# A change to a kernel

A Trainium2 kernel in Tile. Each change is traced through the code before it is run; then its result is given, and at the end why.

## The inputs

From the reference program:

~~~python
D_MODEL = 2048
BATCH = 1
SEQ = 1024
DEPTH = 2
D_MIX = D_MODEL
EPS = 1e-6
SWA_HEAD_DIM = 64
SWA_HEADS = D_MIX // 2 // SWA_HEAD_DIM
SWA_KV_HEADS = 4
SWA_GROUP = SWA_HEADS // SWA_KV_HEADS
SWA_WIDTH = SWA_HEADS * SWA_HEAD_DIM
SWA_KV_WIDTH = SWA_KV_HEADS * SWA_HEAD_DIM
WINDOW = 128
ROT_DIM = SWA_HEAD_DIM // 4
ROPE_THETA = 500000.0
SG_WIDTH = D_MIX // 4
SG_GROUPS = 8
SG_GROUP_DIM = SG_WIDTH // SG_GROUPS
SG_CHUNK = 128
GLA_HEADS = 4
GLA_WIDTH = D_MIX // 4
GLA_DV = GLA_WIDTH // GLA_HEADS
GLA_DK = GLA_DV // 2
GLA_KEY_WIDTH = GLA_HEADS * GLA_DK
GLA_GATE_RANK = 16
GLA_GATE_TAU = 16.0
GLA_CHUNK = 64
IN_SIZES = (SWA_WIDTH, SWA_KV_WIDTH, SWA_KV_WIDTH,
            SG_WIDTH, SG_WIDTH,
            GLA_KEY_WIDTH, GLA_KEY_WIDTH, GLA_WIDTH,
            GLA_GATE_RANK,
            D_MIX)
IN_PROJ_WIDTH = SWA_WIDTH + 2 * SWA_KV_WIDTH + 2 * SG_WIDTH + 2 * GLA_KEY_WIDTH + GLA_WIDTH + GLA_GATE_RANK + D_MIX
_drawn_inputs = setup_inputs
def setup_inputs(seed: int = 0) -> dict:
    key = jax.random.key(seed)
    ks = jax.random.split(key, 17)
    nrm = jax.random.normal
    f32 = jnp.float32
    x = nrm(ks[0], (BATCH, SEQ, D_MODEL), f32)
    c = nrm(ks[1], (BATCH, D_MODEL), f32)
    positions = jax.random.randint(ks[2], (BATCH, 1), 0, 4096, dtype=jnp.int32) + jnp.arange(SEQ, dtype=jnp.int32)[None, :]
    w_mod = nrm(ks[3], (DEPTH, D_MODEL, 3 * D_MODEL), f32) * (0.5 * D_MODEL ** -0.5)
    b_mod = 0.01 * nrm(ks[4], (DEPTH, 3 * D_MODEL), f32)
    g_pre = 1.0 + 0.05 * nrm(ks[5], (DEPTH, D_MODEL), f32)
    g_post = 1.0 + 0.05 * nrm(ks[6], (DEPTH, D_MODEL), f32)
    w_in = nrm(ks[7], (DEPTH, D_MODEL, IN_PROJ_WIDTH), f32) * (D_MODEL ** -0.5)
    w_out = nrm(ks[8], (DEPTH, D_MIX, D_MODEL), f32) * (D_MIX ** -0.5)
    swa_sinks = 0.5 * nrm(ks[9], (DEPTH, SWA_HEADS), f32)
    sg_w = nrm(ks[10], (DEPTH, SG_GROUPS, SG_CHUNK, SG_CHUNK), f32) * (SG_CHUNK ** -0.5)
    sg_b = 1.0 + 0.1 * nrm(ks[11], (DEPTH, SG_GROUPS, SG_CHUNK), f32)
    sg_ln_g = 1.0 + 0.05 * nrm(ks[12], (DEPTH, SG_WIDTH), f32)
    sg_ln_b = 0.02 * nrm(ks[13], (DEPTH, SG_WIDTH), f32)
    gla_w_gate_up = nrm(ks[14], (DEPTH, GLA_GATE_RANK, GLA_KEY_WIDTH), f32) * (GLA_GATE_RANK ** -0.5)
    gla_b_gate = 0.1 * nrm(ks[15], (DEPTH, GLA_KEY_WIDTH), f32)
    gla_norm_g = 1.0 + 0.05 * nrm(ks[16], (DEPTH, GLA_DV), f32)
    return {'x': x, 'c': c, 'positions': positions, 'w_mod': w_mod, 'b_mod': b_mod,
            'g_pre': g_pre, 'g_post': g_post, 'w_in': w_in, 'w_out': w_out, 'swa_sinks': swa_sinks,
            'sg_w': sg_w, 'sg_b': sg_b, 'sg_ln_g': sg_ln_g, 'sg_ln_b': sg_ln_b,
            'gla_w_gate_up': gla_w_gate_up, 'gla_b_gate': gla_b_gate, 'gla_norm_g': gla_norm_g}
def setup_inputs(seed=0):
    import zlib
    import numpy as np
    out = dict(_drawn_inputs(seed))
    spreads = {}
    factors = {'b_mod': 3.028,
     'g_post': 2.672,
     'swa_sinks': 8.0,
     'sg_b': 2.753,
     'sg_ln_g': 7.894,
     'sg_ln_b': 33.546,
     'gla_b_gate': 3.668,
     'gla_norm_g': 3.72}
    for name, (base, spread) in spreads.items():
        noise = np.random.default_rng([zlib.crc32(name.encode()), seed]).standard_normal(out[name].shape)
        drawn = base * np.exp(spread * noise) if base else spread * noise
        out[name] = __import__('jax').numpy.asarray(drawn.astype(out[name].dtype))
    for name, factor in factors.items():
        out[name] = (out[name] * factor).astype(out[name].dtype)
    return out
~~~

## The kernel

This version passes the check below. Parts that the changes do not touch are left out, as marked.

~~~python
from collections import deque
from contextlib import ExitStack
import concourse.bass as bass
import concourse.tile as tile
from concourse import mybir
from concourse.masks import make_identity
from concourse._compat import with_exitstack
F32 = mybir.dt.float32
F32R = mybir.dt.float32r
BF16 = mybir.dt.bfloat16
I32 = mybir.dt.int32
U8 = mybir.dt.uint8
AF = mybir.ActivationFunctionType
ALU = mybir.AluOpType
AX = mybir.AxisListType
PSUM = bass.MemoryType.PSUM
DRAM = bass.MemoryType.DRAM
P = 128
D = 2048
SEQ = 1024
DEPTH = 2
NH = 2
H = SEQ // NH
NT = H // P
NK = D // P
KC = 2
EPS = 1e-6
GROUPS = ("kcq", "q0", "cv", "q1", "zc", "sv", "su", "zb", "za0", "za1")
LAG = {"s": (3, 4), "e": 14, "t": (3, 5)}
GELU_C = 0.7978845608028654
CAP = -640.0
PRIO = 300
WM0 = 9
@with_exitstack
def hybrid_kernel(ctx: ExitStack, tc: tile.TileContext, a, y_out):
    nc = tc.nc
    const = ctx.enter_context(tc.tile_pool(name="const", bufs=1))
    dram = ctx.enter_context(tc.tile_pool(name="dram", bufs=1, space=DRAM))
    act_p = ctx.enter_context(tc.tile_pool(name="act", bufs=16))
    wraw_p = ctx.enter_context(tc.tile_pool(name="wraw", bufs=2))
    whl_p = ctx.enter_context(tc.tile_pool(name="whl", bufs=3))
    t2_p = ctx.enter_context(tc.tile_pool(name="t2", bufs=4))
    sm = ctx.enter_context(tc.tile_pool(name="sm", bufs=2))
    pj = ctx.enter_context(tc.tile_pool(name="pj", bufs=6, space=PSUM))
    mx = ctx.enter_context(tc.tile_pool(name="mx", bufs=2, space=PSUM))
    pools = {}
    V, S, G, PE = nc.vector, nc.scalar, nc.gpsimd, nc.tensor
    def load(out, in_):
        nc.sync.dma_start(out=out, in_=in_)
    def urgent():
        return tc.high_priority(offset=PRIO)
    clock = [0]
    lanes = {}
    def start(name, gen):
        lanes.setdefault(name, [deque(), None, 0])[0].append(gen)
    def step(lane):
        if lane[1] is None:
            if not lane[0]:
                return False
            lane[1] = lane[0].popleft()
        try:
            lane[2] = clock[0] + next(lane[1])
        except StopIteration:
            lane[1] = None
            lane[2] = clock[0]
        return True
    def tick():
        clock[0] += 1
        for lane in lanes.values():
            while (lane[1] is not None or lane[0]) and lane[2] <= clock[0]:
                step(lane)
    def drain(name, until=lambda: False):
        lane = lanes.get(name)
        while lane is not None and not until() and step(lane):
            pass
    def hold(shape=(P, 512), dt=F32):
        return pools["hold"].tile(list(shape), dt, tag="hold", name="hold")
    def t2(shape=(P, 512), dt=F32):
        return t2_p.tile(list(shape), dt, tag="t2", name="t2")
    def junk_tile():
        return sm.tile([P, 512], BF16, tag="junk", name="junk", bufs=1)
    def io_tile():
        return pools["q"].tile([P, 512], F32, tag="q", name="q")
    def mxt():
        return mx.tile([P, 512], F32, tag="mx", name="mx")
    def pjt():
        return pj.tile([P, 512], F32, tag="pj", name="pj")
    def col(n, name):
        return sm.tile([P, n], F32, tag=name, name=name)
    ident = const.tile([P, P], F32, name="ident")
    make_identity(nc, ident)
    ones = const.tile([P, P], F32, name="ones")
    V.memset(ones, 1.0)
    amask = const.tile([P, 2, P], F32, name="amask")
    pmask = const.tile([P, P], U8, name="pmask")
    gmask = const.tile([P, 3, P], U8, name="gmask")
    fcol = const.tile([P, 2], F32, name="fcol")
    load(fcol, a["k_fcol"])
    def rsqrt(out, src, n):
        i = sm.tile([P, n], I32, tag="rq_i", name="rq_i")
        V.tensor_scalar(i, src.bitcast(I32), 1, None, ALU.logical_shift_right)
        V.tensor_scalar(i, i, -1.0, 1597463007.0, ALU.mult, ALU.add)
        yv = i.bitcast(F32)
        for it in range(3):
            w = sm.tile([P, n], F32, tag="rq_w", name="rq_w")
            V.tensor_tensor(w, yv, yv, ALU.mult)
            V.scalar_tensor_tensor(w, w, -0.5, src, ALU.mult, ALU.mult)
            dst = out if it == 2 else sm.tile([P, n], F32, tag="rq_y", name="rq_y")
            V.scalar_tensor_tensor(dst, w, 1.5, yv, ALU.add, ALU.mult)
            yv = dst
    craw = const.tile([P, NK], F32, name="craw")
    load(craw, a["c"])
    sc = const.tile([P, NK], F32, name="sc")
    S.activation(sc, craw, AF.Tanh, scale=0.5)
    V.scalar_tensor_tensor(sc, sc, 1.0, craw, ALU.add, ALU.mult)
    V.tensor_scalar(sc, sc, 0.5, None, ALU.mult)
    cs_d = [[dram.tile([P, H], F32, name=f"cs{h}_{k}") for k in range(2)] for h in range(NH)]
    def rope_tables(h):
        two_pi = 6.283185307179586
        c1 = 6.28125
        c2 = 0.00193500518798828125
        c3 = two_pi - c1 - c2
        magic = 12582912.0
        ang = t2((P, H))
        pi_ = ang.bitcast(I32)
        load(pi_, a["positions"][0:1, h * H:(h + 1) * H].broadcast_to([P, H]))
        V.tensor_copy(ang, pi_)
        V.tensor_scalar(ang, ang, fcol[:, 0:1], None, ALU.mult)
        yield 2
        for k in range(2):
            n = t2((P, H))
            V.tensor_scalar(n, ang, 1.0 / two_pi, 0.25 if k == 0 else 0.0, ALU.mult, ALU.add)
            V.tensor_scalar(n, n, magic, None, ALU.add)
            V.tensor_scalar(n, n, magic, None, ALU.subtract)
            yield 2
            r = t2((P, H))
            V.scalar_tensor_tensor(r, n, -c1, ang, ALU.mult, ALU.add)
            V.scalar_tensor_tensor(r, n, -c2, r, ALU.mult, ALU.add)
            V.scalar_tensor_tensor(r, n, -c3, r, ALU.mult, ALU.add)
            yield 2
            if k == 0:
                V.tensor_scalar(r, r, two_pi / 4, None, ALU.add)
            V.tensor_scalar(r, r, 3.1415925, -3.1415925, ALU.min, ALU.max)
            if k == 1:
                V.tensor_scalar(r, r, fcol[:, 1:2], None, ALU.mult)
            yield 3
            S.activation(r, r, AF.Sin)
            load(cs_d[h][k], r)
            yield 3
    acol = [const.tile([P, NK], F32, name=f"acol{l}") for l in range(DEPTH)]
    bcol = [const.tile([P, NK], F32, name=f"bcol{l}") for l in range(DEPTH)]
    mb = [const.tile([P, 2, NK], F32, name=f"mb{l}") for l in range(DEPTH)]
    gpc = [const.tile([P, NK], F32, name=f"gpc{l}") for l in range(DEPTH)]
    gate_d = [[dram.tile([P, 512], F32, name=f"gate{l}_{n}") for n in range(4)] for l in range(DEPTH)]
    def mod_columns(l, c, acc, partials):
        tp = mxt()
        if partials == P:
            for s in range(4):
                PE.matmul(tp[:, s:s + 1], lhsT=acc[:, s * P:(s + 1) * P], rhs=ones[:, 0:1], start=True, stop=True)
            m = tp[:, 0:4]
        else:
            for s in range(4):
                PE.transpose(tp[:, s * P:(s + 1) * P], acc[:, s * P:(s + 1) * P], ident)
            m = col(4, "mod_m")
            V.tensor_reduce(m, tp.rearrange("p (s r i) -> p s r i", s=4, i=32)[:, :, :, 0], AX.X, ALU.add)
        m = m.rearrange("p (k s) -> p k s", k=2)
        j = slice(2 * c, 2 * c + 2)
        V.tensor_tensor(bcol[l][:, j], m[:, :, 0], mb[l][:, 0, j], ALU.add)
        t = col(2, "mod_t")
        V.tensor_tensor(t, m[:, :, 1], mb[l][:, 1, j], ALU.add)
        V.scalar_tensor_tensor(acol[l][:, j], t, 1.0, gpc[l][:, j], ALU.add, ALU.mult)
    done = set()
    def mod_chunk(l, c):
        acc = pools["ma"].tile([P, 512], F32, tag="ma", name="ma")
        ws = []
        def fetch(k):
            w = pools["wm"].tile([P, 512], F32, tag="wm", name="wm")
            load(w, a["w_mod"][l, c, :, k])
            ws.append(w)
# ... lines 180 to 191 left out
        else:
# ... lines 193 to 200 left out
            V.tensor_tensor(acc, acc, gp, ALU.mult)
            load(gate_d[l][n], acc)
        done.add((l, c))
        yield 2
    rstd = {}
    xsrc = {}
    x1_d = [[dram.tile([4, P, NT, P], F32, name=f"x1_{h}_{n}") for n in range(4)] for h in range(NH)]
    def x_tile(l, h, j):
        return a["x"][h, j] if l == 0 else x1_d[h][j // 4][j % 4]
    def x_row(l, h, n, t):
        src = a["x"][h, 4 * n:4 * n + 4] if l == 0 else x1_d[h][n]
        return src[:, :, t].rearrange("j p c -> p j c")
    def x_stats(h, tile_of):
        ss = sm.tile([P, NT, NK], F32, tag="xss", name="xss", bufs=1)
        for j in range(NK):
            xt = tile_of()
            load(xt, x_tile(0, h, j))
            for t in range(NT):
                junk = junk_tile()
                S.activation(junk[:, 0:P], xt[:, t], AF.Square, accum_out=ss[:, t, j:j + 1])
            yield 4
        finish_stats(0, h, ss)
    def finish_stats(l, h, ss):
        tot = col(NT, "xtot")
        V.tensor_reduce(tot, ss, AX.X, ALU.add)
        V.tensor_scalar(tot, tot, 1.0 / D, EPS, ALU.mult, ALU.add)
        r = const.tile([P, NT], F32, name=f"rstd{l}_{h}")
        rsqrt(r, tot, NT)
        rstd[l, h] = r
    def split(v):
        s = act_p.tile([P, 2, 512], F32R, tag="act", name="act")
        S.copy(s[:, 0], v)
        V.tensor_tensor(s[:, 1], v, s[:, 0].bitcast(F32), ALU.subtract)
        return s
    def h_scale(l, h, xt, eng=V):
        eng.tensor_tensor(xt, xt, rstd[l, h].unsqueeze(2).broadcast_to([P, NT, P]), ALU.mult)
    def h_fill(l, h, j, xt):
        pt = mxt()
        for t in range(NT):
            PE.transpose(pt[:, t * P:(t + 1) * P], xt[:, t], ident)
        v = t2()
        V.tensor_scalar(v, pt, acol[l][:, j:j + 1], bcol[l][:, j:j + 1], ALU.mult, ALU.add)
        return split(v)
    def h_filler_x(h, slots):
        xs = []
        def fetch():
            if len(xs) < NK:
                xt = io_tile()
                load(xt, a["x_f"][len(xs)])
                xs.append(xt)
        for _ in range(3):
            fetch()
        r = hold()
        with urgent():
            diag = t2((P, NT, P))
            for t in range(NT):
                V.tensor_scalar(diag[:, t], ident, rstd[0, h][:, t:t + 1], None, ALU.mult)
            ps = mxt()
            PE.matmul(ps, lhsT=ones, rhs=diag.rearrange("p t c -> p (t c)"), start=True, stop=True)
            S.copy(r, ps)
        def on_k(k):
            with urgent():
                fetch()
                xt = xs[k]
                V.scalar_tensor_tensor(xt, xt, acol[0][:, k:k + 1], r, ALU.mult, ALU.mult)
                b = bcol[0][:, k:k + 1]
                s = act_p.tile([P, 2, 512], F32R, tag="act", name="act")
                S.activation(s[:, 0], xt, AF.Identity, bias=b)
                V.scalar_tensor_tensor(s[:, 1], xt, b, s[:, 0].bitcast(F32), ALU.add, ALU.subtract)
                slots.append(s)
        return on_k
    def h_filler(l, h, slots):
        xs = []
        def fetch():
            if len(xs) < NK:
                xt = io_tile().rearrange("p (t c) -> p t c", t=NT)
                load(xt, x_tile(l, h, len(xs)))
                xs.append(xt)
        for _ in range(3):
            fetch()
        h_scale(l, h, xs[0])
        def on_k(k):
            with urgent():
                fetch()
                if k + 1 < NK:
                    h_scale(l, h, xs[k + 1])
                slots.append(h_fill(l, h, k, xs[k]))
        return on_k
    wsrc = []
# ... lines 290 to 293 left out
    def w_load():
        if wat[0] < len(wsrc):
            src, cols = wsrc[wat[0]]
            wat[0] += 1
            if deep and wat[0] % 2:
                raw = pools["pt"].tile([P, KC, cols], F32, tag="PT", name="wraw2")
            else:
                raw = wraw_p.tile([P, KC, cols], F32, tag="wraw", name="wraw")
            load(raw, src)
            raws.append(raw)
    def w_split():
        if raws:
            raw = raws.popleft()
            hl = whl_p.tile([P, 2] + list(raw.shape[1:]), F32R, tag="whl", name="whl")
            S.copy(hl[:, 0], raw)
            V.tensor_tensor(hl[:, 1], raw, hl[:, 0].bitcast(F32), ALU.subtract)
            ready.append(hl)
            w_load()
    def w_take():
        with urgent():
            w_split()
        return ready.popleft()
    def mm_f(ps, hl, k2, m, slot, k):
        c = slice(m * P, (m + 1) * P)
        whi, wlo = hl[:, 0, k2, c], hl[:, 1, k2, c]
        PE.matmul(ps, lhsT=whi, rhs=slot[:, 0], start=(k == 0), stop=False)
        PE.matmul(ps, lhsT=whi, rhs=slot[:, 1], start=False, stop=False)
        PE.matmul(ps, lhsT=wlo, rhs=slot[:, 0], start=False, stop=(k == NK - 1))
    def mm_t(ps, hl, k2, t, slot, k):
        c = slice(t * P, (t + 1) * P)
        whi, wlo = hl[:, 0, k2], hl[:, 1, k2]
        PE.matmul(ps, lhsT=slot[:, 0, c], rhs=whi, start=(k == 0), stop=False)
        PE.matmul(ps, lhsT=slot[:, 0, c], rhs=wlo, start=False, stop=False)
        PE.matmul(ps, lhsT=slot[:, 1, c], rhs=whi, start=False, stop=(k == NK - 1))
    def group(mm, which, cols, slots, on_k=None):
        ps = [pjt()[:, 0:cols] for _ in which]
        for kc in range(NK // KC):
            hl = w_take()
            for k2 in range(KC):
                k = kc * KC + k2
                for m, w in enumerate(which):
                    mm(ps[m], hl, k2, w, slots[k], k)
                    tick()
                if on_k is not None:
                    on_k(k)
        return ps
    def proj_f(cols, slots, on_k=None):
        return group(mm_f, range(cols // P), 512, slots, on_k)
    def proj_t(cols, slots, on_k=None, toks=range(NT)):
        return group(mm_t, toks, cols, slots, on_k)
    swap = [i + 8 if i < 8 else i - 8 if i < 16 else i for i in range(32)]
    def att():
        return pools["at"].tile([P, 512], F32, tag="at", name="at")
    def rope(dst, raw, cst):
        sh = att()
        V.stream_shuffle(sh, raw, swap)
        V.tensor_tensor(dst, raw, cst[0], ALU.mult)
        V.tensor_tensor(sh, sh, cst[1], ALU.mult)
        V.tensor_tensor(dst, dst, sh, ALU.add)
    def silu2(dst, ps):
        t = t2()
        S.activation(t, ps, AF.Tanh, scale=0.5)
        V.scalar_tensor_tensor(dst, t, 1.0, ps, ALU.add, ALU.mult)
    def gelu2(dst, ps):
        x = t2()
        u = t2()
        with urgent():
            S.copy(x, ps)
        S.activation(u, x, AF.Square)
        V.tensor_scalar(u, u, 0.044715, 1.0, ALU.mult, ALU.add)
        V.tensor_tensor(u, u, x, ALU.mult)
        S.activation(u, u, AF.Tanh, scale=GELU_C)
        V.scalar_tensor_tensor(dst, u, 1.0, x, ALU.add, ALU.mult)
    y_d = [[dram.tile([P, 512], F32, name=f"y{h}_{j}") for j in range(NK)] for h in range(NH)]
    state = {}
    turn = [0]
    states = [const.tile([P, 2, 2, P], F32, name=f"gstate{k}") for k in range(2)]
# ... lines 371 to 374 left out
    wup_t = const.tile([64, 256], F32, name="wup_t")
# ... lines 376 to 388 left out
    def att_split(q):
        qs = pools["qs"].tile([P, 2, H], F32R, tag="qs", name="qs")
        for p in range(2):
            r, o = slice(64 * p, 64 * p + 64), slice(64 - 64 * p, 128 - 64 * p)
            S.copy(qs[r, p], q[r])
            V.tensor_tensor(qs[o, p], q[r], qs[r, p].bitcast(F32), ALU.subtract)
        return qs
    def attention(l, h, g0, qt, vt, cst):
        rope(qt[0], qt[0], cst)
        yield 5
        qs = att_split(qt[0])
        yield 6
        for m in range(4):
            i = 4 * g0 + m
            j = i // 4
            M = pools["m"].tile([P, 2, NT, P], F32, tag="M", name="M")
# ... lines 405 to 452 left out
            for p in range(2):
# ... lines 454 to 456 left out
                pt = pools["pt"].tile([P, 2, NT, P], F32, tag="PT", name="PT")
# ... lines 458 to 474 left out
    def tok_to_y(h, ytok, base):
        for c in range(4):
            tp = mxt()
            for n in range(NT):
                PE.transpose(tp[:, n * P:(n + 1) * P], ytok[n][:, c * P:(c + 1) * P], ident)
            yt = att()
            S.copy(yt, tp)
            load(y_d[h][base + c], yt)
            yield 3
# ... lines 484 to 509 left out
    def gla_scores(l, h, i, cq, ck, b):
# ... lines 511 to 528 left out
        def put(p, ps, m, parts):
            pv = ps.rearrange("p (n t) -> p n t", t=P)
            for e, c in parts:
                V.copy_predicated(sts[p][e, :, c], gmask[e, m, c].unsqueeze(1).broadcast_to(list(sts[p][e, :, c].shape)),
                                  pv[e, :, c])
        rows = [slice(64 * p, 64 * p + 64) for p in range(2)]
        quads = [slice(e, e + 32) for e in range(0, P, 32)]
        def near(lhs, rhs, m):
            ps = [mxt() for _ in range(2)]
            for n in range(NT):
                for e in quads:
                    o = slice(n * P + e.start, n * P + e.stop)
                    for p, r in enumerate(rows):
                        PE.matmul(ps[p][e, o], lhsT=lhs[r, o], rhs=rhs[r, o], start=True, stop=True)
            for p in range(2):
                put(p, ps[p], m, [(e, e) for e in quads])
        xs = []
# ... lines 546 to 550 left out
        ps = [mxt() for _ in range(2)]
        def far(x, hs, n):
            for e in range(0, P, 2 * hs):
                o = n * P + e
                for p, r in enumerate(rows):
                    PE.matmul(ps[p][e:e + hs, o + hs:o + 2 * hs], lhsT=x[r, o:o + hs], rhs=x[r, o + hs:o + 2 * hs],
                              start=True, stop=True)
# ... lines 558 to 578 left out
        S.activation(kk, dq, AF.Exp, scale=-1.0 / 16)
        S.activation(dq, dq, AF.Exp, scale=1.0 / 16)
# ... lines 581 to 586 left out
        S.activation(qd, b, AF.Exp, scale=1.0 / 16)
        el = sm.tile([P, NT], F32, tag=f"el{i}", name=f"el{i}")
# ... lines 589 to 593 left out
        S.activation(kd, kd, AF.Exp, scale=-1.0 / 16)
# ... lines 595 to 602 left out
    def gla_blocks(l, h, res, cv):
        outs = []
        halves = (slice(0, 64), slice(64, P))
        for n in range(NT):
# ... lines 607 to 630 left out
            if not last:
                st = states[turn[0] % 2]
                turn[0] += 1
                for i in range(2):
                    for p, t in enumerate(halves):
                        if first:
                            V.tensor_copy(st[t, p, i], sp[t, i * P:(i + 1) * P])
                        else:
                            V.scalar_tensor_tensor(st[t, p, i], state[l][t, p, i], res[i][2][t, n:n + 1],
                                                   sp[t, i * P:(i + 1) * P], ALU.mult, ALU.add)
                state[l] = st
            yield 7
        ss = sm.tile([P, NT, 4], F32, tag="gss", name="gss")
        for n in range(NT):
            for hd in range(4):
                junk = junk_tile()
                S.activation(junk[:, 0:P], outs[n][:, hd], AF.Square, accum_out=ss[:, n, hd:hd + 1])
        ssf = ss.rearrange("p n h -> p (n h)")
        V.tensor_scalar(ssf, ssf, 1.0 / P, EPS, ALU.mult, ALU.add)
        rs = sm.tile([P, NT, 4], F32, tag="grs", name="grs")
        rsqrt(rs.rearrange("p n h -> p (n h)"), ssf, 16)
        for n in range(NT):
            V.tensor_tensor(outs[n], outs[n], rs[:, n].unsqueeze(2).broadcast_to([P, 4, P]), ALU.mult)
            yield 1
        return outs
    def in_phase(l, h, slots, pre=None):
        cst = []
        for k in range(2):
            t = pools["cs"].tile([P, H], F32, tag=f"cs{k}", name=f"cs{k}")
            load(t, cs_d[h][k])
            cst.append(t)
        def evac(n, tile_of, ps, scale=1.0):
            out = []
            with tc.high_priority(offset=600):
                for m in range(n):
                    t = tile_of()
                    if scale == 1.0:
                        S.copy(t, ps[m])
                    else:
                        S.activation(t, ps[m], AF.Copy, scale=scale)
                    out.append(t)
            return out
        def keys(kraw):
            for j in range(2):
                rope(kraw[j], kraw[j], cst)
                yield 5
                split_keys(j, kraw[j], h == 0)
                yield 5
        ps = pre or proj_f(512, slots)
        kraw = evac(2, t2, ps)
        cq = evac(2, hold, ps[2:], 0.125)
        start("att", keys(kraw))
        ps = ps[4:] + proj_f(P, slots) if pre else proj_f(256, slots)
        ck = evac(2, hold, ps)
        ps = proj_t(272, slots)
        vt = evac(4, lambda: pools["v"].tile([P, 272], F32, tag="v", name="v"), ps)
        vt = [vprev.get(l)] + vt
        vprev[l] = vt[-1]
        res = []
        outs = []
        def gla_a():
            b = yield from gates(l, [t[:, 256:272] for t in vt[1:]])
            for i in range(2):
                res.append((yield from gla_scores(l, h, i, cq[i], ck[i], b[i])))
        def gla_b(cv):
            outs.extend((yield from gla_blocks(l, h, res, cv)))
        start("gla", gla_a())
        qt = evac(4, io_tile, proj_f(512, slots))
        start("att", attention(l, h, 0, qt, vt, cst))
        cv = evac(4, hold, proj_t(512, slots))
        start("gla", gla_b(cv))
        ps = proj_f(512, slots)
        drain("att", until=lambda: lanes["att"][1] is None)
        qt = evac(4, io_tile, ps)
        start("att", attention(l, h, 1, qt, vt, cst))
        ps = proj_t(512, slots)
        zt = []
        for n in range(NT):
            t = hold()
            with urgent():
                silu2(t, ps[n])
            zt.append(t)
        def gla_c():
            gn = t2()
            load(gn.rearrange("p (h d) -> p h d", h=4), a["gla_norm_g"][l:l + 1].unsqueeze(1).broadcast_to([P, 4, P]))
            for n in range(NT):
                V.scalar_tensor_tensor(zt[n], zt[n], 0.5, gn, ALU.mult, ALU.mult)
                of = outs[n].rearrange("p h d -> p (h d)")
                V.tensor_tensor(of, of, zt[n], ALU.mult)
                yield 2
            yield from tok_to_y(h, [o.rearrange("p h d -> p (h d)") for o in outs], 12)
        start("gla", gla_c())
        ps = proj_t(512, slots)
        vn = []
        for n in range(NT):
            vn.append(hold())
            gelu2(vn[n], ps[n])
        def norm():
            mv = sm.tile([P, NT, 2], F32, tag="ln_mv", name="ln_mv")
            for n in range(NT):
                st = col(6, "ln_st")
                V.bn_stats(st, vn[n])
                V.bn_aggr(mv[:, n], st)
# ... lines 734 to 748 left out
        ps = proj_f(512, slots)
# ... lines 750 to 754 left out
        ps = proj_f(512, slots)
# ... lines 756 to 786 left out
        def za(ps, g):
            out = []
            with urgent():
                for m in range(4):
                    s = hold()
                    silu2(s, ps[m])
                    yt = io_tile()
                    load(yt, y_d[h][4 * g + m])
                    V.tensor_tensor(s, s, yt, ALU.mult)
                    out.append(s)
            return out
        ps = proj_f(512, slots)
# ... lines 799 to 803 left out
        def fetch():
            if len(yts) < 8:
                yt = io_tile()
                load(yt, y_d[h][8 + len(yts)])
                yts.append(yt)
        def on_k(k):
            with urgent():
                if k >= 1:
                    fetch()
                if k < 4:
                    ys.append(split(s0[k]))
                elif k < 12:
                    ys.append(split(yts[k - 4]))
        ps = proj_f(512, slots, on_k)
# ... lines 818 to 821 left out
    def out_phase(l, h, ys, fill, cuts=(tuple(range(NT)),)):
        og = {}
        xr = {}
        ss = sm.tile([P, NT, 4], F32, tag="oss", name="oss")
        def finals(toks):
# ... lines 827 to 830 left out
            ro = col(nt, "ro")
            rsqrt(ro, tot, nt)
            sx = sm.tile([P, NT, 4], F32, tag="xss4", name="xss4")
            todo = [(t, n) for n in range(4) for t in toks]
            def fetch(t, n):
                if (t, n) not in xr:
                    xr[t, n] = t2()
                    load(xr[t, n].rearrange("p (j c) -> p j c", j=4), x_row(l, h, n, t))
            for i, (t, n) in enumerate(todo):
                for nxt in todo[i:i + 2]:
                    fetch(*nxt)
                o = og[t, n]
                m = toks.index(t)
                V.scalar_tensor_tensor(o, o, ro[:, m:m + 1], xr[t, n], ALU.mult, ALU.add)
                if l == DEPTH - 1:
                    r0 = h * H + t * P
                    load(y_out[0, r0:r0 + P, n * 512:(n + 1) * 512], o)
                else:
                    S.activation(junk_tile(), o, AF.Square, accum_out=sx[:, t, n:n + 1])
                    load(x_row(l + 1, h, n, t), o.rearrange("p (j c) -> p j c", j=4))
                yield 3
            if l < DEPTH - 1:
                finish_stats(l + 1, h, sx)
        for n in range(4):
            gt = pools["gp"].tile([P, 512], F32, tag="gp", name="gp")
            drain("mod", until=lambda: (l, 8 + n) in done)
            load(gt, gate_d[l][n])
            for toks in cuts if n == 3 else (tuple(range(NT)),):
                if n == 3 and len(cuts) > 1 and toks == cuts[-1]:
                    spare = [io_tile() for _ in range(4)] + [k[:, 0:512].bitcast(F32) for k in kh]
                    for n2 in range(4):
                        for t in toks:
                            xr[t, n2] = spare.pop(0)
                            load(xr[t, n2].rearrange("p (j c) -> p j c", j=4), x_row(l, h, n2, t))
                ps = proj_t(512, ys, fill() if n == 3 and fill else None, toks)
                with urgent():
                    for m, t in enumerate(toks):
                        S.activation(junk_tile(), ps[m], AF.Square, accum_out=ss[:, t, n:n + 1])
                        o = hold()
                        V.tensor_tensor(o, ps[m], gt, ALU.mult)
                        og[t, n] = o
                if n == 3:
                    start("fin", finals(toks))
    phases = [(l, h) for l in range(DEPTH) for h in range(NH)]
    for l, h in phases:
        G_ = [(a["w_in"][l, k], 512) for k in range(len(GROUPS))]
        seq = [G_[0], (a["w_ck"][l], 256), (a["w_vcg"][l], 272)] + G_[1:]
        if (l, h) == (0, 0):
            seq = [(a["w_ck"][l, :, :, P:], P)] + seq[2:]
        cuts = [[(src[:, k:k + KC], c) for k in range(0, NK, KC)] for src, c in seq]
        outs_ = [[(a["w_out"][l, n][:, k:k + KC], 512) for k in range(0, NK, KC)] for n in range(4)]
        cuts += outs_ + (outs_[3:] if (l, h) == phases[-1] else [])
        for c in cuts:
            wsrc.extend(c)
    slots = []
    with tc.tile_pool(name="start", bufs=1) as st:
        scb = st.tile([P, NK, 32], F32, name="scb")
        V.tensor_copy(scb, sc.unsqueeze(2).broadcast_to([P, NK, 32]))
        xg = [st.tile([P, 4, NT, P], F32, name=f"x0_{g}") for g in range(4)]
        ss0 = sm.tile([P, NT, 4], F32, tag="xss4", name="xss4")
        load(mb[0], a["b_mod_col"][0])
        load(gpc[0], a["g_pre"][0])
        ws = deque()
        raw_a, raw_b, hl_a, hl_b = deque(), deque(), deque(), deque()
        def first_load(c):
            if c < 8:
                k = slice(c * KC, (c + 1) * KC)
                pool, tag = (st, "raw_a") if c % 3 == 2 else (wraw_p, "wraw")
                r = pool.tile([P, KC, 512], F32, tag=tag, name="raw_a")
                load(r, a["w_in"][0, 0, :, k])
                raw_a.append(r)
                r = st.tile([P, KC, P], F32, name="raw_b", bufs=3)
                load(r, a["w_ck"][0, :, k, 0:P])
                raw_b.append(r)
        def first_split(c):
            if c < 8:
                for raw, hls, cols in ((raw_a, hl_a, 512), (raw_b, hl_b, P)):
                    r = raw.popleft()
                    if cols == P:
                        hl = st.tile([P, 2, KC, P], F32R, name="hl_b", bufs=2)
                    else:
                        hl = whl_p.tile([P, 2, KC, 512], F32R, tag="whl", name="whl")
                    S.copy(hl[:, 0], r)
                    V.tensor_tensor(hl[:, 1], r, hl[:, 0].bitcast(F32), ALU.subtract)
                    hls.append(hl)
        def mod_load(i):
            if i < 64:
                w = st.tile([P, 2, 512], F32, name="wm0", bufs=WM0)
                load(w, a["w_mod"][0, i // 8, :, 2 * (i % 8):2 * (i % 8) + 2])
                ws.append(w)
        for i in range(WM0 - 1):
            mod_load(i)
        for g in range(4):
            load(xg[g], a["x"][0, 4 * g:4 * g + 4].rearrange("j p t c -> p j t c"))
        for _ in rope_tables(0):
            pass
        first_load(0)
        for g in range(4):
            for t in range(NT):
                S.activation(junk_tile().rearrange("p (j c) -> p j c", j=4), xg[g][:, :, t], AF.Square,
                             accum_out=ss0[:, t, g:g + 1])
        finish_stats(0, 0, ss0)
        psk = [pjt() for _ in range(5)]
        mps = pjt()
        def work():
            for c in range(8):
                if c < 7:
                    first_split(c + 1)
                    first_load(c + 3)
                else:
                    w_split()
                    w_split()
                if c in (5, 6):
                    w_load()
                hls = [hl_a.popleft(), hl_b.popleft()]
                for k2 in range(KC):
                    k = c * KC + k2
                    for m in range(5):
                        mm_f(psk[m], hls[m // 4], k2, m % 4, slots[k], k)
                        yield
        def tail(c, acc):
            mod_columns(0, c, acc, 4)
            yield
            for j in (2 * c, 2 * c + 1):
                pt = mxt()
                for t in range(NT):
                    PE.transpose(pt[:, t * P:(t + 1) * P], xg[j // 4][:, j % 4, t], ident)
                v = t2()
                V.tensor_scalar(v, pt, acol[0][:, j:j + 1], bcol[0][:, j:j + 1], ALU.mult, ALU.add)
                slots.append(split(v))
                yield
        todo = work()
        rest = iter(())
        at = [0]
        def go(n=1):
            for _ in range(n):
                if at[0] // 5 < min(len(slots), NK):
                    at[0] += 1
                    next(todo)
        first_split(0)
        for c in range(8):
            for q in range(8):
                mod_load(8 * c + q + WM0 - 1)
                w = ws.popleft()
                for kk in range(2):
                    k = 2 * q + kk
                    r = 32 * (k % 4)
                    PE.matmul(mps[r:r + 32, :], lhsT=scb[:, k], rhs=w[:, kk], start=(k < 4), stop=(k >= 12))
                if q in (2, 3):
                    h_scale(0, 0, xg[c // 2][:, 2 * (c % 2) + q - 2], G)
                if c == 0 and q in (2, 5):
                    first_load(1 + q // 4)
                if q >= 1:
                    next(rest, None)
                go()
            acc = st.tile([P, 512], F32, name="mod_acc", bufs=2)
            with urgent():
                S.copy(acc, mps)
            go(2)
            rest = tail(c, acc)
            if c in (0, 7):
                for _ in rest:
                    pass
        for _ in todo:
            pass
    load(mb[1], a["b_mod_col"][1])
    load(gpc[1], a["g_pre"][1])
    load(amask, a["k_amask"])
    pm32 = t2((P, P), I32)
    load(pm32, a["k_pmask"])
    V.tensor_copy(pmask, pm32)
    gm32 = t2((P, 3, P), I32)
    load(gm32, a["k_gmask"])
    V.tensor_copy(gmask, gm32)
    for l in range(DEPTH):
        s_ = const.tile([P, 16], F32, name=f"nsink{l}")
        load(s_, a["swa_sinks"][l:l + 1].broadcast_to([P, 16]))
        V.tensor_scalar(s_, s_, -1.0, None, ALU.mult)
        nsink.append(s_)
        b_ = const.tile([P, 2], F32, name=f"bgate{l}")
# ... lines 1011 to 1015 left out
    for name, bufs in (("hold", 16), ("gp", 1), ("cs", 1), ("v", 6), ("q", 4), ("qs", 1), ("m", 1), ("pt", 2), ("wm", 2), ("at", 2),
                       ("ma", 1), ("kk", 1)):
        pools[name] = ctx.enter_context(tc.tile_pool(name=name, bufs=bufs))
    kh = [pools["kk"].tile([P, P + H], F32R, name=f"kh{g}") for g in range(4)]
    kl = [pools["kk"].tile([P, P + H], F32R, name=f"kl{j}") for j in range(2)]
    start("mod", iter((60,)))
    for n in range(4):
        start("mod", mod_chunk(0, 8 + n))
    start("mod", rope_tables(1))
    start("mod", x_stats(1, lambda: pools["wm"].tile([P, NT, P], F32, tag="wm", name="wm")))
    for c in range(12):
        start("mod", mod_chunk(1, c))
    pre = psk
    for k, (l, h) in enumerate(phases):
        ys = in_phase(l, h, slots, pre)
        pre = None
        slots = []
        def fill(k=k, slots=slots):
            l2, h2 = phases[k + 1]
            if l2 != l:
                drain("mod")
            drain("mod", until=lambda: (l2, h2) in rstd)
            drain("fin")
            return h_filler(l2, h2, slots) if l2 else h_filler_x(h2, slots)
        if k + 1 < len(phases):
            out_phase(l, h, ys, fill)
        else:
            deep.append(True)
            w_load()
            w_load()
            out_phase(l, h, ys, None, ((0, 1), (2, 3)))
    drain("fin")
_INS = ["x", "x_f", "c", "positions", "w_mod", "b_mod", "b_mod_col", "g_pre", "g_post", "w_in", "w_vcg", "w_ck",
        "w_out", "swa_sinks", "sg_w", "sg_b", "sg_ln_g", "sg_ln_b", "gla_w_gate_up", "gla_b_gate", "gla_norm_g",
        "k_amask", "k_pmask", "k_gmask", "k_fcol"]
def layout(i):
    import numpy as np
    L = DEPTH
# ... lines 1054 to 1058 left out
    w = i["w_in"]
    def ktiles(cols):
        m = w[:, :, cols]
        return m.reshape(L, 16, P, -1).transpose(0, 2, 1, 3)
    r = np.arange
    cols = {
        "kcq": np.concatenate([r(1024, 1280), r(2560, 2816)]),
        "q0": qc[:512], "q1": qc[512:],
        "sv": r(2048, 2560), "su": r(1536, 2048), "zb": r(4624, 5136),
        "cv": r(3072, 3584), "zc": r(5136, 5648),
        "za0": 3600 + qc[:512], "za1": 3600 + qc[512:],
    }
    o = {}
    o["w_in"] = np.stack([ktiles(cols[g]) for g in GROUPS], axis=1)
    o["w_vcg"] = ktiles(np.concatenate([r(1280, 1536), r(3584, 3600)]))
    o["w_ck"] = ktiles(r(2816, 3072))
    rows = np.concatenate([qc[:512], r(1024, 2048), qc[512:]])
    o["w_out"] = i["w_out"][:, rows].reshape(L, 16, P, 4, 512).transpose(0, 3, 2, 1, 4)
    o["x"] = i["x"].reshape(NH, NT, P, 16, P).transpose(0, 3, 2, 1, 4)
    o["x_f"] = i["x"][0, H:].T.reshape(16, P, H)
    o["c"] = i["c"].reshape(16, P).T
    o["positions"] = i["positions"]
    wm = i["w_mod"].reshape(L, 16, P, 3 * D)
    shift, scale, gate = (wm[..., k * D:(k + 1) * D] for k in range(3))
    ss = np.stack([shift.reshape(L, 16, P, 8, 2, P), scale.reshape(L, 16, P, 8, 2, P)], axis=5)
    chunks = np.concatenate([ss.reshape(L, 16, P, 8, 512), gate.reshape(L, 16, P, 4, 512)], axis=3)
    o["w_mod"] = chunks.transpose(0, 3, 2, 1, 4)
    o["b_mod"] = i["b_mod"]
    o["b_mod_col"] = i["b_mod"].reshape(L, 3, 16, P)[:, 0:2].transpose(0, 3, 1, 2)
    o["g_pre"] = i["g_pre"].reshape(L, 16, P).transpose(0, 2, 1)
    o["g_post"] = i["g_post"]
    o["swa_sinks"] = i["swa_sinks"][:, heads]
    o["sg_w"] = i["sg_w"].transpose(0, 3, 1, 2)
    o["sg_b"] = i["sg_b"].reshape(L, 4, 2, P).transpose(0, 2, 1, 3)
    o["sg_ln_g"] = i["sg_ln_g"]
    o["sg_ln_b"] = i["sg_ln_b"]
    o["gla_w_gate_up"] = i["gla_w_gate_up"]
    o["gla_b_gate"] = i["gla_b_gate"].reshape(L, 2, P).transpose(0, 2, 1)
    o["gla_norm_g"] = i["gla_norm_g"]
    k, q = np.meshgrid(r(P), r(P), indexing="ij")
    o["k_amask"] = np.stack([k <= q, k > q], axis=1).astype(np.float32)
    o["k_pmask"] = (q <= k).astype(np.int32)
    def lev(hs):
        return (k // (2 * hs) == q // (2 * hs)) & (k % (2 * hs) < hs) & (q % (2 * hs) >= hs)
# ... lines 1103 to 1109 left out
def kernel(**inputs):
# ... lines 1111 to 1118 left out
    for name in _INS:
        a = _np.ascontiguousarray(laid[name])
        arrays[f"in_{name}_dram"] = a
        args[name] = nc.dram_tensor(f"in_{name}_dram", a.shape, _mybir.dt.from_np(a.dtype), kind="ExternalInput").ap()
    out = nc.dram_tensor("out_0_dram", (1, SEQ, D), _mybir.dt.float32, kind="ExternalOutput").ap()
# ... lines 1124 to 1128 left out
~~~

## The check

Each version is built for the chip and then run in the instruction-level simulator with its race detector on. The run must end, and the outputs must be finite and agree with the reference within bounds. A version can fail by a data race, a semaphore race, a deadlock, NaN or inf, wrong values, a read of memory that it has not written, or a refusal by the build. The simulator fills memory that was never written with NaN and refuses most reads of bytes that still belong to an earlier tile. Tile gives a tile its slot at its first write; tiles of one tag take their slots in the order in which the code first writes them, while other ready work may be reordered; a deadlock over slots is found when the kernel is built.

## Change 1, to the kernel above

~~~diff
--- before.py
+++ after.py
@@ -30,7 +30,7 @@
 GELU_C = 0.7978845608028654
 CAP = -640.0
 PRIO = 300
-WM0 = 9
+WM0 = 12
 @with_exitstack
 def hybrid_kernel(ctx: ExitStack, tc: tile.TileContext, a, y_out):
     nc = tc.nc
@@ -96,16 +96,16 @@
     gmask = const.tile([P, 3, P], U8, name="gmask")
     fcol = const.tile([P, 2], F32, name="fcol")
     load(fcol, a["k_fcol"])
-    def rsqrt(out, src, n):
-        i = sm.tile([P, n], I32, tag="rq_i", name="rq_i")
+    def rsqrt(out, src, n, pool=sm):
+        i = pool.tile([P, n], I32, tag="rq_i", name="rq_i")
         V.tensor_scalar(i, src.bitcast(I32), 1, None, ALU.logical_shift_right)
         V.tensor_scalar(i, i, -1.0, 1597463007.0, ALU.mult, ALU.add)
         yv = i.bitcast(F32)
         for it in range(3):
-            w = sm.tile([P, n], F32, tag="rq_w", name="rq_w")
+            w = pool.tile([P, n], F32, tag="rq_w", name="rq_w")
             V.tensor_tensor(w, yv, yv, ALU.mult)
             V.scalar_tensor_tensor(w, w, -0.5, src, ALU.mult, ALU.mult)
-            dst = out if it == 2 else sm.tile([P, n], F32, tag="rq_y", name="rq_y")
+            dst = out if it == 2 else yv
             V.scalar_tensor_tensor(dst, w, 1.5, yv, ALU.add, ALU.mult)
             yv = dst
     craw = const.tile([P, NK], F32, name="craw")
@@ -246,7 +246,7 @@
         def fetch():
             if len(xs) < NK:
                 xt = io_tile()
-                load(xt, a["x_f"][len(xs)])
+                load(xt, a["x_f"][1, len(xs)])
                 xs.append(xt)
         for _ in range(3):
             fetch()
@@ -680,8 +680,7 @@
         kraw = evac(2, t2, ps)
         cq = evac(2, hold, ps[2:], 0.125)
         start("att", keys(kraw))
-        ps = ps[4:] + proj_f(P, slots) if pre else proj_f(256, slots)
-        ck = evac(2, hold, ps)
+        ck = evac(2, hold, ps[4:] if pre else proj_f(256, slots))
         ps = proj_t(272, slots)
         vt = evac(4, lambda: pools["v"].tile([P, 272], F32, tag="v", name="v"), ps)
         vt = [vprev.get(l)] + vt
@@ -876,7 +875,7 @@
         G_ = [(a["w_in"][l, k], 512) for k in range(len(GROUPS))]
         seq = [G_[0], (a["w_ck"][l], 256), (a["w_vcg"][l], 272)] + G_[1:]
         if (l, h) == (0, 0):
-            seq = [(a["w_ck"][l, :, :, P:], P)] + seq[2:]
+            seq = seq[2:]
         cuts = [[(src[:, k:k + KC], c) for k in range(0, NK, KC)] for src, c in seq]
         outs_ = [[(a["w_out"][l, n][:, k:k + KC], 512) for k in range(0, NK, KC)] for n in range(4)]
         cuts += outs_ + (outs_[3:] if (l, h) == phases[-1] else [])
@@ -884,113 +883,115 @@
             wsrc.extend(c)
     slots = []
     with tc.tile_pool(name="start", bufs=1) as st:
+        load(mb[0], a["b_mod_col"][0])
+        load(gpc[0], a["g_pre"][0])
+        xq = [act_p.tile([P, 2, H], F32, tag="act", name="xq") for _ in range(8)]
+        for c in range(8):
+            load(xq[c], a["x_f"][0, 2 * c:2 * c + 2].rearrange("j p t -> p j t"))
         scb = st.tile([P, NK, 32], F32, name="scb")
         V.tensor_copy(scb, sc.unsqueeze(2).broadcast_to([P, NK, 32]))
-        xg = [st.tile([P, 4, NT, P], F32, name=f"x0_{g}") for g in range(4)]
-        ss0 = sm.tile([P, NT, 4], F32, tag="xss4", name="xss4")
-        load(mb[0], a["b_mod_col"][0])
-        load(gpc[0], a["g_pre"][0])
         ws = deque()
         raw_a, raw_b, hl_a, hl_b = deque(), deque(), deque(), deque()
         def first_load(c):
             if c < 8:
                 k = slice(c * KC, (c + 1) * KC)
-                pool, tag = (st, "raw_a") if c % 3 == 2 else (wraw_p, "wraw")
-                r = pool.tile([P, KC, 512], F32, tag=tag, name="raw_a")
+                r = wraw_p.tile([P, KC, 512], F32, tag="wraw", name="raw_a")
                 load(r, a["w_in"][0, 0, :, k])
                 raw_a.append(r)
-                r = st.tile([P, KC, P], F32, name="raw_b", bufs=3)
-                load(r, a["w_ck"][0, :, k, 0:P])
+                r = st.tile([P, KC, 256], F32, name="raw_b", bufs=2)
+                load(r, a["w_ck"][0, :, k])
                 raw_b.append(r)
         def first_split(c):
             if c < 8:
-                for raw, hls, cols in ((raw_a, hl_a, 512), (raw_b, hl_b, P)):
+                for raw, hls, cols in ((raw_a, hl_a, 512), (raw_b, hl_b, 256)):
                     r = raw.popleft()
-                    if cols == P:
-                        hl = st.tile([P, 2, KC, P], F32R, name="hl_b", bufs=2)
+                    if cols == 256:
+                        hl = st.tile([P, 2, KC, cols], F32R, name="hl_b", bufs=2)
                     else:
-                        hl = whl_p.tile([P, 2, KC, 512], F32R, tag="whl", name="whl")
+                        hl = whl_p.tile([P, 2, KC, cols], F32R, tag="whl", name="whl")
                     S.copy(hl[:, 0], r)
                     V.tensor_tensor(hl[:, 1], r, hl[:, 0].bitcast(F32), ALU.subtract)
                     hls.append(hl)
-        def mod_load(i):
-            if i < 64:
-                w = st.tile([P, 2, 512], F32, name="wm0", bufs=WM0)
-                load(w, a["w_mod"][0, i // 8, :, 2 * (i % 8):2 * (i % 8) + 2])
-                ws.append(w)
-        for i in range(WM0 - 1):
-            mod_load(i)
-        for g in range(4):
-            load(xg[g], a["x"][0, 4 * g:4 * g + 4].rearrange("j p t c -> p j t c"))
-        for _ in rope_tables(0):
-            pass
+        def mod_load(c, qs=range(8)):
+            if c < 8:
+                for q in qs:
+                    w = st.tile([P, 2, 512], F32, name="wm0", bufs=WM0)
+                    load(w, a["w_mod"][0, c, :, 2 * q:2 * q + 2])
+                    ws.append(w)
+        mod_load(0)
         first_load(0)
-        for g in range(4):
-            for t in range(NT):
-                S.activation(junk_tile().rearrange("p (j c) -> p j c", j=4), xg[g][:, :, t], AF.Square,
-                             accum_out=ss0[:, t, g:g + 1])
-        finish_stats(0, 0, ss0)
-        psk = [pjt() for _ in range(5)]
-        mps = pjt()
+        mod_load(1, range(4))
+        sums = mxt()
+        for c in range(8):
+            sq = st.tile([P, 2, H], F32, name="sq", bufs=2)
+            S.activation(sq, xq[c], AF.Square)
+            s2 = st.tile([P, H], F32, name="s2", bufs=2)
+            V.tensor_tensor(s2, sq[:, 0], sq[:, 1], ALU.add)
+            PE.matmul(sums, lhsT=ones, rhs=s2, start=(c == 0), stop=(c == 7))
+        r0 = st.tile([P, H], F32, name="r0")
+        V.tensor_scalar(r0, sums, 1.0 / D, EPS, ALU.mult, ALU.add)
+        rsqrt(r0, r0, H, st)
+        psk = [pjt() for _ in range(6)]
         def work():
             for c in range(8):
                 if c < 7:
                     first_split(c + 1)
-                    first_load(c + 3)
+                    first_load(c + 2)
                 else:
                     w_split()
                     w_split()
-                if c in (5, 6):
+                if c in (6, 7):
                     w_load()
                 hls = [hl_a.popleft(), hl_b.popleft()]
                 for k2 in range(KC):
                     k = c * KC + k2
-                    for m in range(5):
+                    for m in range(6):
                         mm_f(psk[m], hls[m // 4], k2, m % 4, slots[k], k)
                         yield
-        def tail(c, acc):
-            mod_columns(0, c, acc, 4)
-            yield
-            for j in (2 * c, 2 * c + 1):
-                pt = mxt()
-                for t in range(NT):
-                    PE.transpose(pt[:, t * P:(t + 1) * P], xg[j // 4][:, j % 4, t], ident)
-                v = t2()
-                V.tensor_scalar(v, pt, acol[0][:, j:j + 1], bcol[0][:, j:j + 1], ALU.mult, ALU.add)
-                slots.append(split(v))
-                yield
-        todo = work()
-        rest = iter(())
-        at = [0]
-        def go(n=1):
-            for _ in range(n):
-                if at[0] // 5 < min(len(slots), NK):
-                    at[0] += 1
-                    next(todo)
-        first_split(0)
-        for c in range(8):
-            for q in range(8):
-                mod_load(8 * c + q + WM0 - 1)
+        def mod_products(mps, part):
+            for q in range(4 * part, 4 * part + 4):
                 w = ws.popleft()
                 for kk in range(2):
                     k = 2 * q + kk
                     r = 32 * (k % 4)
                     PE.matmul(mps[r:r + 32, :], lhsT=scb[:, k], rhs=w[:, kk], start=(k < 4), stop=(k >= 12))
-                if q in (2, 3):
-                    h_scale(0, 0, xg[c // 2][:, 2 * (c % 2) + q - 2], G)
-                if c == 0 and q in (2, 5):
-                    first_load(1 + q // 4)
-                if q >= 1:
-                    next(rest, None)
-                go()
+        def columns(c, mps):
             acc = st.tile([P, 512], F32, name="mod_acc", bufs=2)
+            S.copy(acc, mps)
+            mod_columns(0, c, acc, 4)
+        def fill(c):
+            for j in range(2):
+                k = 2 * c + j
+                xt, b = t2(), bcol[0][:, k:k + 1]
+                V.scalar_tensor_tensor(xt, xq[c][:, j], acol[0][:, k:k + 1], r0, ALU.mult, ALU.mult)
+                s = act_p.tile([P, 2, 512], F32R, tag="act", name="act")
+                S.activation(s[:, 0], xt, AF.Identity, bias=b)
+                V.scalar_tensor_tensor(s[:, 1], xt, b, s[:, 0].bitcast(F32), ALU.add, ALU.subtract)
+                slots.append(s)
+        todo = work()
+        def go(n):
+            for _ in range(n):
+                next(todo)
+        first_split(0)
+        for c in range(8):
+            mps = mxt()
+            mod_products(mps, 0)
+            if c:
+                go(5)
+            mod_load(c + 1, range(4, 8))
+            if c == 0:
+                first_load(1)
+            mod_products(mps, 1)
+            mod_load(c + 2, range(4))
             with urgent():
-                S.copy(acc, mps)
-            go(2)
-            rest = tail(c, acc)
-            if c in (0, 7):
-                for _ in rest:
+                columns(c, mps)
+                fill(c)
+            if c:
+                go(7)
+            if c == 1:
+                for _ in rope_tables(0):
                     pass
+        go(12)
         for _ in todo:
             pass
     load(mb[1], a["b_mod_col"][1])
@@ -1075,7 +1076,7 @@
     rows = np.concatenate([qc[:512], r(1024, 2048), qc[512:]])
     o["w_out"] = i["w_out"][:, rows].reshape(L, 16, P, 4, 512).transpose(0, 3, 2, 1, 4)
     o["x"] = i["x"].reshape(NH, NT, P, 16, P).transpose(0, 3, 2, 1, 4)
-    o["x_f"] = i["x"][0, H:].T.reshape(16, P, H)
+    o["x_f"] = i["x"][0].T.reshape(16, P, NH, H).transpose(2, 0, 1, 3)
     o["c"] = i["c"].reshape(16, P).T
     o["positions"] = i["positions"]
     wm = i["w_mod"].reshape(L, 16, P, 3 * D)
~~~

### Trace

1. The hunks in order:
- `WM0` goes from 9 to 12 (slots of tag `wm0`).
- `rsqrt` takes a pool, and its middle iterations write `yv` in place; tag `rq_y` disappears.
- `h_filler_x` indexes `x_f` with a leading 1.
- `ck` comes from `ps[4:]` when `pre` is given, instead of partly from `proj_f(P)`.
- The weight sequence of (0,0) drops the half `w_ck` group.
- The start block is rewritten. `xq` sits in eight `act` slots. `raw_a` uses only `wraw`, and `raw_b` and `hl_b` are 256 wide. The sum of squares is taken by matmul in an `mx` bank, `r0` replaces `rstd[0, 0]`, `psk` has six banks, and `mps` moves to `mx`. `go` gets fixed counts.
- `layout` gives `x_f` the shape [2,16,128,512].

2. `rsqrt(r0, r0, H, st)` has `out` equal to `src`. Is `src` lost early? `dst = out if it == 2 else yv`: iterations 0 and 1 write only `i`'s bytes. At iteration 2, `w` has already taken `src`, and the write to `r0` reads only `w` and `yv`. In the in-place step `(w + 1.5) * yv`, source and destination are the same elements, with no partial overlap. `rq_w` has one slot in `st`, and each `w` is last read before the next is first written. Other callers lose only the separate `rq_y` tile; `yv` has no later reader of its old value.

3. `x_f`: `x[0].T.reshape(16, P, NH, H).transpose(2, 0, 1, 3)` puts feature 128k+p, token 512h+t at [h,k,p,t]. `a["x_f"][0, 2*c:2*c+2].rearrange("j p t -> p j t")` is [128,2,512], matching `xq[c]`. The other reader uses [1,k], and `fill` reaches `h_filler_x` only for (0,1). Both readers agree with the new layout.

4. Does `act` run out? It has 16 slots of 4 KiB. `xq` takes 8 and `fill(0)`..`fill(3)` take the other 8. At c=4, k=8 and k=9 need the slots of `xq[0]` and `xq[1]`, last read in `fill(0)` and `fill(1)`. At c=6, k=12 and 13 take those of `xq[4]` and `xq[5]`. At c=7, k=14 takes that of `xq[6]`, done in `fill(6)`. k=15 takes that of `xq[7]`, whose last reader is the `xt` operation with j=1, written before `s` in that same trip. The tightest case closes on `V.scalar_tensor_tensor(xt, xq[c][:, j], ...)` preceding `S.activation(s[:, 0], xt, ...)`.

5. `wm0` slots: `mod_load(0)` takes 8 and `mod_load(1, range(4))` takes 4, which makes 12. At c=0, part 0 reads q 0..3, then four tiles (chunk 1, q 4..7) are loaded; part 1 reads q 4..7, then chunk 2 q 0..3. The deque order is chunk 0 q0..7, chunk 1 q0..3, chunk 1 q4..7, which is what c=1 pops. At c=6, `mod_load(7, range(4, 8))` loads the last four and chunk 8 is refused. 64 tiles are loaded and 64 popped.

6. PSUM: `pj` has 6 slots and `psk` fills them. `mx` has 2. `sums` is in one and `mps`(0) in the other; the first `tp` needs one of them released, and the release of `sums` follows `V.tensor_scalar(r0, sums, ...)`. `mps`(1) needs `mps`(0) released, which follows `S.copy(acc, mps)`. Neither depends on a later `mx` tile, so there is no cycle. At c=7 the rotation is the same. `sums` and each `psk` group own a whole bank, so one group's `start` cannot clear another's bits. In `mps`, k=0..3 start four separate quadrants and k=12..15 end them; the Trainium skill's PSUM page makes the zero region bank × written quadrants, so these starts are independent.

7. Does `work` read `slots` too early? It yields 8·2·6 = 96 times. `go(5)` and `go(7)` for c=1..7 give 84, and `go(12)` gives 96. At c=1 the twelve calls use slots 0 and 1, appended by `fill(0)`. At c=4 they use slots 6 and 7, from `fill(3)`. At c=7 they use slots 12 and 13, and the last twelve use 14 and 15. No index is early and no bare `next(todo)` meets the end.

8. Raw weights: `first_load(0)`, then `first_split(0)`, and at c=0 `first_load(1)`. The first `go(5)` at c=1 runs `first_split(1)`, whose deque holds one tile, then `first_load(2)` into chunk 0's already split slot. At work trip 3, split 4 then load 5 reuses chunk 3's slot, split a trip before. At trip 6, `first_split(7)` is followed by one `w_load`. At trip 7 the first `w_split` pops that tile and loads another, the second pops the new one and loads again, then `w_load` adds one. Result: two in `ready`, two in `raws`, fitting `wraw` (2). `whl` holds chunk 7 plus two, fitting 3; chunks 5 and 6 have no later matmuls.

9. The moved second `w_load` raised a question: can the second `w_split` find `raws` empty and skip? `w_split` itself calls `w_load()` after popping, so it does not.

10. `ck`: `mm_f(psk[m], hls[m // 4], k2, m % 4, ...)` for m=4,5 takes columns 0..127 and 128..255 of the 256-wide `hl_b`. `ps[4:]` has exactly two tiles. `seq[2:]` begins with `w_vcg`, which is what the first `proj_t(272)` takes. Weight order and consumption agree.

11. Statistics: each `s2` adds two squared feature tiles, and `ones` sums 128 partitions into every output row over eight matmuls, `start` at c=0 and `stop` at c=7. All 2048 features enter, then 1/D and EPS. `fill` computes x·acol·r0 + bcol and its residual, the same value `h_filler_x` forms. `acol` and `bcol` for 2c, 2c+1 are written by `columns(c, mps)` just before. One `VectorE` input is PSUM in the `r0` operation, which is legal; no GpSimd instruction touches PSUM.

12. Removed writers: `rstd[0, 0]` is no longer made. The printed readers ask for (0,1), (1,0), (1,1) through `fill`; `h_scale(0, 0, ...)` is gone. `finals` rereads `a["x"]` from DRAM. `rope_tables(0)` now runs at c=1, still before `in_phase` loads `cs_d[0]`. `fcol` was loaded at the top. Its `t2` use keeps at most three of four slots live, and the next `fill` needs one at a time.

13. Space of `start`, in KiB. Old: 2 + 32 + 4 + 3 + 4 + 36 + 4 = 85. New: `scb` 2, `raw_b` 4, `hl_b` 8, `wm0` 48, `sq` 8, `s2` 4, `r0` 2, `rq_i` 2, `rq_w` 2, `mod_acc` 4 = 84. The pool does not grow.

14. Names: `r0` in `finals` is local there, so the outer tile is not rebound. The inner `fill(c)` is used up before `def fill(k=k, slots=slots)` replaces it, and `slots = []` comes after `work` ends.

15. Lane timing: in (0,0) 16 ticks disappear. `keys` (four yields of 5) now overlaps the 64 ticks of `proj_t(272)`, and `attention` follows it in the same lane. Modulation results remain guarded by `drain("mod", until=...)`. The bodies of `mod_chunk`, `gla_scores` and part of `attention` are left out, so their slot use under shifted ticks cannot be counted.

16. Weighing: no fault was met. The riskiest new access is the last `act` tile over `xq[7]`, closed by the j=1 read coming before that tile's first write. Next is the in-place `r0`, closed by `w` consuming `src` first. The remaining doubt is the shifted interleaving through left-out lines. The forecast is a pass.

Verdict before the run: it passes the check (chance of passing: 87 in 100).

### Result

The version passed the check. It also gave the right result on a Trainium2 chip.

## Why change 1 passed

A near version deadlocked:

~~~text
DeadlockException: Deadlock detected!
Tile pj_1173 (needed by I-1182, InstMatmult from kernel.py::325) is waiting for a slot of tag 'pj' (without tag= or offset=, a tile's tag is its name) of pool 'pj' (bufs=6); all of that tag's slots are held by pj_273, pj_274, pj_275, pj_276, pj_277, pj_278.
Tile wraw_1180 (needed by I-1181, InstDMACopy from kernel.py::49) is waiting for a slot of tag 'wraw' (without tag= or offset=, a tile's tag is its name) of pool 'wraw' (bufs=2); all of that tag's slots are held by wraw_1053, wraw_1055.
[cut]
~~~

From that version to this one:

~~~diff
--- before.py
+++ after.py
@@ -963,6 +963,6 @@
             for j in range(2):
                 k = 2 * c + j
-                xt, b = xq[c][:, j], bcol[0][:, k:k + 1]
-                V.scalar_tensor_tensor(xt, xt, acol[0][:, k:k + 1], r0, ALU.mult, ALU.mult)
+                xt, b = t2(), bcol[0][:, k:k + 1]
+                V.scalar_tensor_tensor(xt, xq[c][:, j], acol[0][:, k:k + 1], r0, ALU.mult, ALU.mult)
                 s = act_p.tile([P, 2, 512], F32R, tag="act", name="act")
                 S.activation(s[:, 0], xt, AF.Identity, bias=b)
~~~

The tightest place is the last trip of `fill`, c = 7, j = 1. Tag `act` has 16 slots: eight hold `xq`, and k = 0 to 7 take the other eight. Each later k = 8 + i takes the slot of `xq[i]`, so k = 15 needs that of `xq[7]`.

Here `xt` is a `t2()` tile. `V.scalar_tensor_tensor(xt, xq[c][:, j], ...)` is the last reader of `xq[7]` and comes before `S.activation(s[:, 0], xt, AF.Identity, bias=b)`, the first write of `s`. The slot can be released in time.

In the near version `xt` was `xq[c][:, j]` itself. For k = 15 that activation needed the slot of the tile it reads, and the following vector instruction read it again. The tile could not be released before its own readers ran, and they waited for its slot.

The printed message names only `pj` and `wraw`; the `act` line is likely in the cut part. Both fit as followers: without `slots[15]` the products in `psk` cannot end, so its six banks stay held by `pj_273` to `pj_278`, and the weight pipeline backs up behind them. The deciding rule is the check's text on slots at first write, with the code's counts. The build found this deadlock, so no program existed for a chip.

The trace in hindsight. Step 4 decided it: it maps k = 14 and 15 to the slots of `xq[6]` and `xq[7]` and closes on the separate `xt` read before `s` is written, which is the very line the near version lacked. Step 15 rested partly on left-out lines; the pass settles that the shifted ticks cause no fault in the simulator, and the chip run gave right values too.

To carry over. When tiles of one tag are both source and destination of a loop that wraps the slots, check the last trip: the new tile's first write must not itself, nor anything that depends on it, read the tile whose slot it takes.
